# Overlapping the layer-1 input projection with the tail of the shared key/value phase (forget-gate log path) across the sync, scalar, vector and tensor queues

A Trainium2 kernel in raw Bass, reviewed for correctness before it was run.

## The reference

~~~python
import math
import jax, jax.numpy as jnp
from jax import lax
import numpy as np
D_MODEL = 1024
BATCH = 1
SEQ = 512
DEPTH = 2
DEC_BATCH = 8
DEC_SEQ = 1
PAST_LEN = 1024
PAGE_SIZE = 128
N_A = DEPTH // 2
HEAD_DIM = 64
MIX_WIDTH = D_MODEL
MEM_HEADS = 4
MEM_WIDTH = MEM_HEADS * HEAD_DIM
SEQ_WIDTH = MIX_WIDTH - MEM_WIDTH
SSM_GROUP = 16
SSM_GROUPS = SEQ_WIDTH // SSM_GROUP
SSM_STATE = 64
FOX_HEADS = SEQ_WIDTH // HEAD_DIM
N_MEM = 256
D_FF = (11 * D_MODEL) // 4
CONV_W = 3
Q_BLOCK = 128
EPS = 1e-6
NEG_INF = -1e30
EIG_CLIP = -1e-4
ATTN_SCALE = HEAD_DIM ** -0.5
kernel_name = 's5_fox_yoco_decoder_step'
F32 = jnp.float32
def rmsnorm(x, g):
    xf = x.astype(F32)
    y = xf * lax.rsqrt(jnp.mean(xf * xf, axis=-1, keepdims=True) + EPS)
    return y.astype(x.dtype) * g
def s5_discretize(lam_re, lam_im, log_dt, b_re, b_im):
    lr = jnp.minimum(lam_re.astype(F32), EIG_CLIP)
    li = lam_im.astype(F32)
    dt = jnp.exp(log_dt.astype(F32))[:, None]
    mag = jnp.exp(lr * dt)
    ar = mag * jnp.cos(li * dt)
    ai = mag * jnp.sin(li * dt)
    den = lr * lr + li * li
    nr = ar - 1.0
    fr = (nr * lr + ai * li) / den
    fi = (ai * lr - nr * li) / den
    br = b_re.astype(F32)
    bi = b_im.astype(F32)
    bbr = fr[..., None] * br - fi[..., None] * bi
    bbi = fr[..., None] * bi + fi[..., None] * br
    return ar, ai, bbr, bbi
def _ssm_combine(e1, e2):
    a1r, a1i, b1r, b1i = e1
    a2r, a2i, b2r, b2i = e2
    return (a2r * a1r - a2i * a1i, a2r * a1i + a2i * a1r,
            a2r * b1r - a2i * b1i + b2r, a2r * b1i + a2i * b1r + b2i)
def s5_mix(u, h0r, h0i, lam_re, lam_im, log_dt, b_re, b_im, c_re, c_im, d_skip, w_glu, b_glu):
    bsz, t, _ = u.shape
    ar, ai, bbr, bbi = s5_discretize(lam_re, lam_im, log_dt, b_re, b_im)
    uf = u.astype(F32).reshape(bsz, t, SSM_GROUPS, SSM_GROUP)
    bu_r = jnp.einsum('btgc,gpc->btgp', uf, bbr)
    bu_i = jnp.einsum('btgc,gpc->btgp', uf, bbi)
    a_r = jnp.broadcast_to(ar, (1, t) + ar.shape)
    a_i = jnp.broadcast_to(ai, (1, t) + ai.shape)
    pr, pim, hr, hi = lax.associative_scan(_ssm_combine, (a_r, a_i, bu_r, bu_i), axis=1)
    h0r = h0r.astype(F32)[:, None]
    h0i = h0i.astype(F32)[:, None]
    hr = hr + pr * h0r - pim * h0i
    hi = hi + pr * h0i + pim * h0r
    y = (jnp.einsum('btgp,gcp->btgc', hr, c_re.astype(F32))
         - jnp.einsum('btgp,gcp->btgc', hi, c_im.astype(F32)))
    y = y.reshape(bsz, t, SEQ_WIDTH) + d_skip.astype(F32) * u.astype(F32)
    y = jax.nn.gelu(y).astype(u.dtype)
    y = y * jax.nn.sigmoid(y @ w_glu + b_glu)
    return y, hr[:, -1], hi[:, -1]
def mem_kv(mem, g, w):
    kv = rmsnorm(mem, g) @ w
    k, v = jnp.split(kv, 2, axis=-1)
    shape = mem.shape[:2] + (MEM_HEADS, HEAD_DIM)
    return k.reshape(shape), v.reshape(shape)
def mem_attention(q, mk, mv):
    s = jnp.einsum('bthd,bmhd->bhtm', q, mk).astype(F32) * ATTN_SCALE
    p = jax.nn.softmax(s, axis=-1).astype(mv.dtype)
    return jnp.einsum('bhtm,bmhd->bthd', p, mv)
def shared_kv(s, g, w_kv, b_f):
    bsz, t, _ = s.shape
    z = rmsnorm(s, g) @ w_kv
    k = z[..., :SEQ_WIDTH].reshape(bsz, t, FOX_HEADS, HEAD_DIM)
    v = z[..., SEQ_WIDTH:2 * SEQ_WIDTH].reshape(bsz, t, FOX_HEADS, HEAD_DIM)
    logf = jax.nn.log_sigmoid(z[..., 2 * SEQ_WIDTH:].astype(F32) + b_f.astype(F32)).astype(s.dtype)
    return k, v, logf
def fox_block(q, k, v, cq, ck, qpos, kpos):
    s = jnp.einsum('bqhd,bkhd->bhqk', q, k).astype(F32) * ATTN_SCALE
    s = s + jnp.transpose(cq, (0, 2, 1))[..., None] - jnp.transpose(ck, (0, 2, 1))[:, :, None, :]
    mask = kpos[None, :] <= qpos[:, None]
    s = jnp.where(mask, s, NEG_INF)
    p = jax.nn.softmax(s, axis=-1).astype(v.dtype)
    return jnp.einsum('bhqk,bkhd->bqhd', p, v)
def fox_prompt(q, k, v, logf):
    bsz, t, h, dh = q.shape
    nb = t // Q_BLOCK
    c = jnp.cumsum(logf.astype(F32), axis=1)
    qb = q.reshape(bsz, nb, Q_BLOCK, h, dh).swapaxes(0, 1)
    cqb = c.reshape(bsz, nb, Q_BLOCK, h).swapaxes(0, 1)
    pos = jnp.arange(t, dtype=jnp.int32)
    posb = pos.reshape(nb, Q_BLOCK)
    out = lax.map(lambda blk: fox_block(blk[0], k, v, blk[1], c, blk[2], pos), (qb, cqb, posb))
    return out.swapaxes(0, 1).reshape(bsz, t, h, dh)
def fox_sample(q, k_new, v_new, logf_new, k_past, v_past, logf_past):
    k = jnp.concatenate([k_past, k_new.astype(k_past.dtype)], axis=1)
    v = jnp.concatenate([v_past, v_new.astype(v_past.dtype)], axis=1)
    logf = jnp.concatenate([logf_past.astype(F32), logf_new.astype(F32)], axis=1)
    c = jnp.cumsum(logf, axis=1)
    t_new = q.shape[1]
    total = k.shape[1]
    past = total - t_new
    kpos = jnp.arange(total, dtype=jnp.int32)
    return fox_block(q, k, v, c[:, past:], c, kpos[past:], kpos)
def causal_dwconv(u, prev, w, b):
    t = u.shape[1]
    ext = jnp.concatenate([prev.astype(u.dtype), u], axis=1)
    y = ext[:, 0:t] * w[0]
    for j in range(1, CONV_W):
        y = y + ext[:, j:j + t] * w[j]
    return y + b, ext[:, t:]
def conv_ffn(h, w_up, cw, cb, w_down, prev):
    u = h @ w_up
    y, new_prev = causal_dwconv(u, prev, cw, cb)
    g, val = jnp.split(y, 2, axis=-1)
    return (jax.nn.silu(g) * val) @ w_down, new_prev
def run_trunk(x, mem_ks, mem_vs, ssm_r0, ssm_i0, conv_prev, fox_attend, p):
    bsz, t, _ = x.shape
    new_r, new_i, new_conv = [], [], []
    kv_rows = None
    for l in range(DEPTH):
        if l == N_A:
            kv_rows = shared_kv(x, p['kv_norm'], p['w_kv'], p['b_f'])
        h = rmsnorm(x, p['norm_mix_pre'][l])
        z = h @ p['w_in'][l]
        z_seq = z[..., :SEQ_WIDTH]
        q_mem = z[..., SEQ_WIDTH:].reshape(bsz, t, MEM_HEADS, HEAD_DIM)
        if l < N_A:
            seq_out, hr, hi = s5_mix(z_seq, ssm_r0[l], ssm_i0[l], p['lam_re'][l], p['lam_im'][l],
                                     p['log_dt'][l], p['b_re'][l], p['b_im'][l], p['c_re'][l],
                                     p['c_im'][l], p['d_skip'][l], p['w_glu'][l], p['b_glu'][l])
            new_r.append(hr)
            new_i.append(hi)
        else:
            q = z_seq.reshape(bsz, t, FOX_HEADS, HEAD_DIM)
            seq_out = fox_attend(q, kv_rows[0], kv_rows[1], kv_rows[2]).reshape(bsz, t, SEQ_WIDTH)
        mem_out = mem_attention(q_mem, mem_ks[l], mem_vs[l]).reshape(bsz, t, MEM_WIDTH)
        o = jnp.concatenate([seq_out.astype(x.dtype), mem_out.astype(x.dtype)], axis=-1) @ p['w_out'][l]
        x = x + rmsnorm(o, p['norm_mix_post'][l])
        f, cp = conv_ffn(rmsnorm(x, p['norm_ffn_pre'][l]), p['w_up'][l], p['conv_w'][l],
                         p['conv_b'][l], p['w_down'][l], conv_prev[l])
        new_conv.append(cp)
        x = x + rmsnorm(f, p['norm_ffn_post'][l])
    return x, jnp.stack(new_r), jnp.stack(new_i), jnp.stack(new_conv), kv_rows
def setup_inputs(seed: int = 0) -> dict:
    key = jax.random.key(seed)
    ks = iter(jax.random.split(key, 48))
    def nrm(shape, scale):
        return jax.random.normal(next(ks), shape, F32) * scale
    n_pages = PAST_LEN // PAGE_SIZE
    n_used = DEC_BATCH * n_pages
    n_pool = n_used + max(1, n_used // 4)
    f2 = 2 * D_FF
    g, pp, cc = SSM_GROUPS, SSM_STATE, SSM_GROUP
    d = D_MODEL
    out = {}
    out['x_prompt'] = nrm((BATCH, SEQ, d), 1.0)
    out['x_sample'] = nrm((DEC_BATCH, DEC_SEQ, d), 1.0)
    out['state_ssm_re'] = nrm((N_A, DEC_BATCH, g, pp), 0.5)
    out['state_ssm_im'] = nrm((N_A, DEC_BATCH, g, pp), 0.5)
    out['cache_k'] = nrm((n_pool, PAGE_SIZE, FOX_HEADS, HEAD_DIM), 1.0)
    out['cache_v'] = nrm((n_pool, PAGE_SIZE, FOX_HEADS, HEAD_DIM), 1.0)
    out['cache_logf'] = jax.nn.log_sigmoid(nrm((n_pool, PAGE_SIZE, FOX_HEADS), 1.0) + 2.5)
    out['cache_mem_k'] = nrm((DEPTH, DEC_BATCH, N_MEM, MEM_HEADS, HEAD_DIM), 1.0)
    out['cache_mem_v'] = nrm((DEPTH, DEC_BATCH, N_MEM, MEM_HEADS, HEAD_DIM), 1.0)
    out['state_ffn_conv'] = nrm((DEPTH, DEC_BATCH, CONV_W - 1, f2), 1.0)
    out['page_table'] = jax.random.permutation(next(ks), n_pool)[:n_used].reshape(DEC_BATCH, n_pages).astype(jnp.int32)
    out['mem_prompt'] = nrm((BATCH, N_MEM, d), 1.0)
    out['w_in'] = nrm((DEPTH, d, MIX_WIDTH), d ** -0.5)
    out['w_out'] = nrm((DEPTH, MIX_WIDTH, d), MIX_WIDTH ** -0.5)
    out['norm_mix_pre'] = 1.0 + nrm((DEPTH, d), 0.05)
    out['norm_mix_post'] = 1.0 + nrm((DEPTH, d), 0.05)
    out['norm_ffn_pre'] = 1.0 + nrm((DEPTH, d), 0.05)
    out['norm_ffn_post'] = 1.0 + nrm((DEPTH, d), 0.05)
    out['mem_norm'] = 1.0 + nrm((DEPTH, d), 0.05)
    out['w_mem_kv'] = nrm((DEPTH, d, 2 * MEM_WIDTH), d ** -0.5)
    out['lam_re'] = -0.5 + nrm((N_A, g, pp), 0.01)
    out['lam_im'] = math.pi * jnp.arange(pp, dtype=F32) + nrm((N_A, g, pp), 0.01)
    out['log_dt'] = jax.random.uniform(next(ks), (N_A, g), F32, math.log(1e-3), math.log(1e-1))
    out['b_re'] = nrm((N_A, g, pp, cc), (2.0 * cc) ** -0.5)
    out['b_im'] = nrm((N_A, g, pp, cc), (2.0 * cc) ** -0.5)
    out['c_re'] = nrm((N_A, g, cc, pp), 0.5)
    out['c_im'] = nrm((N_A, g, cc, pp), 0.5)
    out['d_skip'] = nrm((N_A, SEQ_WIDTH), 0.5)
    out['w_glu'] = nrm((N_A, SEQ_WIDTH, SEQ_WIDTH), SEQ_WIDTH ** -0.5)
    out['b_glu'] = nrm((N_A, SEQ_WIDTH), 0.01)
    out['kv_norm'] = 1.0 + nrm((d,), 0.05)
    out['w_kv'] = nrm((d, 2 * SEQ_WIDTH + FOX_HEADS), d ** -0.5)
    out['b_f'] = jax.random.uniform(next(ks), (FOX_HEADS,), F32, 1.0, 4.0)
    out['w_up'] = nrm((DEPTH, d, f2), d ** -0.5)
    out['conv_w'] = nrm((DEPTH, CONV_W, f2), CONV_W ** -0.5)
    out['conv_b'] = nrm((DEPTH, f2), 0.01)
    out['w_down'] = nrm((DEPTH, D_FF, d), D_FF ** -0.5)
    return out
def reference(x_prompt, x_sample, state_ssm_re, state_ssm_im, cache_k, cache_v, cache_logf,
              cache_mem_k, cache_mem_v, state_ffn_conv, page_table, mem_prompt,
              w_in, w_out, norm_mix_pre, norm_mix_post, norm_ffn_pre, norm_ffn_post,
              mem_norm, w_mem_kv, lam_re, lam_im, log_dt, b_re, b_im, c_re, c_im, d_skip,
              w_glu, b_glu, kv_norm, w_kv, b_f, w_up, conv_w, conv_b, w_down):
    p = dict(w_in=w_in, w_out=w_out, norm_mix_pre=norm_mix_pre, norm_mix_post=norm_mix_post,
             norm_ffn_pre=norm_ffn_pre, norm_ffn_post=norm_ffn_post, lam_re=lam_re, lam_im=lam_im,
             log_dt=log_dt, b_re=b_re, b_im=b_im, c_re=c_re, c_im=c_im, d_skip=d_skip,
             w_glu=w_glu, b_glu=b_glu, kv_norm=kv_norm, w_kv=w_kv, b_f=b_f, w_up=w_up,
             conv_w=conv_w, conv_b=conv_b, w_down=w_down)
    bp = x_prompt.shape[0]
    mem_pairs = [mem_kv(mem_prompt, mem_norm[l], w_mem_kv[l]) for l in range(DEPTH)]
    p_mem_k = jnp.stack([m[0] for m in mem_pairs])
    p_mem_v = jnp.stack([m[1] for m in mem_pairs])
    zeros_ssm = jnp.zeros((N_A, bp, SSM_GROUPS, SSM_STATE), F32)
    zeros_conv = jnp.zeros((DEPTH, bp, CONV_W - 1, 2 * D_FF), x_prompt.dtype)
    y_prompt, p_ssm_re, p_ssm_im, p_conv, p_kv = run_trunk(
        x_prompt, p_mem_k, p_mem_v, zeros_ssm, zeros_ssm, zeros_conv, fox_prompt, p)
    p_k, p_v, p_logf = p_kv
    bs = x_sample.shape[0]
    k_past = cache_k[page_table].reshape(bs, -1, FOX_HEADS, HEAD_DIM)
    v_past = cache_v[page_table].reshape(bs, -1, FOX_HEADS, HEAD_DIM)
    logf_past = cache_logf[page_table].reshape(bs, -1, FOX_HEADS)
    def fox_attend_sample(q, k_new, v_new, logf_new):
        return fox_sample(q, k_new, v_new, logf_new, k_past, v_past, logf_past)
    y_sample, s_ssm_re, s_ssm_im, s_conv, s_kv = run_trunk(
        x_sample, cache_mem_k, cache_mem_v, state_ssm_re, state_ssm_im, state_ffn_conv,
        fox_attend_sample, p)
    s_k, s_v, s_logf = s_kv
    return (y_prompt, y_sample, p_ssm_re, p_ssm_im, p_k, p_v, p_logf, p_mem_k, p_mem_v, p_conv,
            s_ssm_re, s_ssm_im, s_k, s_v, s_logf, s_conv)
_drawn_inputs = setup_inputs
def setup_inputs(seed=0):
    import zlib
    import numpy as np
    out = dict(_drawn_inputs(seed))
    spreads = {}
    factors = {'lam_re': 4.14, 'b_glu': 8.0, 'conv_b': 4.861}
    for name, (base, spread) in spreads.items():
        noise = np.random.default_rng([zlib.crc32(name.encode()), seed]).standard_normal(out[name].shape)
        drawn = base * np.exp(spread * noise) if base else spread * noise
        out[name] = __import__('jax').numpy.asarray(drawn.astype(out[name].dtype))
    for name, factor in factors.items():
        out[name] = (out[name] * factor).astype(out[name].dtype)
    return out
~~~

## The kernel before

This version passed the check below.

Parts that the change does not touch are left out, as marked.

~~~python
import math
from contextlib import ExitStack
import numpy as np
import concourse.bass as bass
from concourse import mybir
F32 = mybir.dt.float32
F32R = mybir.dt.float32r
I32 = mybir.dt.int32
ALU = mybir.AluOpType
ACT = mybir.ActivationFunctionType
AX = mybir.AxisListType
P = 128
T = 512
NB = 8
NT = T + NB
HALF = ((0, 264), (264, NT))
D = 1024
KD = D // P
DFF = 2816
KF = DFF // P
KH = KF // 2
SEQW = 768
KS = SEQW // P
HEADS = 12
MEMH = 4
DH = 64
NMEM = 256
PAST = 1024
PAGE = 128
PAGES = PAST // PAGE
GROUPS, STATE, CH = 48, 64, 16
PAIRS = GROUPS // 2
CHUNK = 8
NCH = T // CHUNK
THIRDS = 3
TP = PAIRS // THIRDS
TG = GROUPS // THIRDS
EPS = 1e-6
NEG = -1e30
SCALE = DH ** -0.5
TWO_PI = 2 * math.pi
ROUND = 12582912.0
PI_LO = 3.1415925
# ... lines 44 to 111 left out
STEPS = HEADS + 3
DECAY_STEP = HEADS - 1
SOFTMAX_STEP = HEADS
# ... lines 115 to 128 left out
def program(nc, I, O):
    PH, PANELS = phases()
    J, FJ = misc_jobs(), fox_jobs()
    ctx = ExitStack()
    with ctx:
        def sb(name, shape, dt=F32):
            return ctx.enter_context(nc.sbuf_tensor(name, shape, dt))
# ... lines 136 to 267 left out
        PT = [a(f"PT{s}", [P, 1280]) for s in range(2)]
# ... lines 269 to 283 left out
        z_dram = nc.dram_tensor("z_scratch", [SEQW, NT], F32, kind="Internal").ap()
        y_dram = nc.dram_tensor("y_scratch", [SEQW, NT], F32, kind="Internal").ap()
        assert nc.sbuf_base == nc_base
        big = [ctx.enter_context(nc.psum_tensor(f"big{n}", [P, 512], F32)) for n in range(4)]
        misc = [ctx.enter_context(nc.psum_tensor(f"misc{n}", [P, 512], F32)) for n in range(4)]
        def sem(name):
            return ctx.enter_context(nc.semaphore(name))
# ... lines 291 to 296 left out
        S = {}
# ... lines 298 to 318 left out
        OFF = dict(mix_pre=0, mix_post=16, ffn_pre=32, ffn_post=48, mem=64, kv=80, dskip=88, bglu=94)
        def gain(name, k, l=0):
            c = OFF[name] + (l * KD if name not in ("kv", "dskip", "bglu") else 0) + k
            return gains[:, c:c + 1]
        block = ctx.enter_context(nc.Block())
        @block.sync
        def _(sp):
# ... lines 326 to 328 left out
            def store(dst, src, **kw):
                sp.dma_start(dst, src, **kw).then_inc(s_("stored"), 16)
                stores[0] += 1
            def weights(name, src, after=None, start=0, stop=None):
                kb, n, base, _ = PH[name]
                def one(i, q, half):
# ... lines 335 to 389 left out
            bc_load(0)
            weights("win0", cols(I["w_in"][0]))
            for l in range(2):
                sp.wait_ge(s_("memtok_ready"), 4 * (l + 1))
# ... lines 394 to 454 left out
            mem_k(0, mb[0], 1)
            weights("glu", cols(I["w_glu"][0]))
            weights("wout0", cols(I["w_out"][0]), stop=2)
            for b in range(2, NB):
                mem_k(0, mb[0], b)
            weights("wout0", cols(I["w_out"][0]), start=2)
            def conv_out(l, m):
                for a_ in conv_rows(m) if m >= 0 else ():
# ... lines 463 to 467 left out
            def ffn_weights(l):
                for f in range(2):
                    wu = I["w_up"][l].rearrange("(k p) n -> p k n", p=P)
                    def up(i, wu=wu, f=f):
                        it, half = i
                        return wu[:, :, bass.ds(it * P + (f * KH + half * KF) * P, P)]
                    kb, n, base, _ = PH[f"up{l}{f}"]
                    with sp.Fori(0, KH) as it:
                        for half in range(2):
                            slot = (base + half) % 2
                            sp.wait_ge(lo_made, it * 2 + (base + half - 1))
                            sp.dma_start(raw[slot][:, 0:KD, :], up((it, half))).then_inc(raw_loaded[slot], 16)
                    weights(f"down{l}{f}", cols(I["w_down"][l], (f * KH * P, (f + 1) * KH * P)),
                            (lambda i: conv_out(l, i - 4)) if f else None)
                for m in range(4, 8):
                    conv_out(l, m)
                store(O["sample_ffn_conv"][l, :, 0, :], I["state_ffn_conv"][l, :, 1, :])
            ffn_weights(0)
            def store_k(i):
                m = i - 4
                if 0 <= m < 6:
                    sp.wait_ge(s_("ktok_ready"), m + 1)
                    sp.dma_start(O["prompt_k"][0].rearrange("(c p) h d -> p c (h d)", p=P)[:, :, m * P:(m + 1) * P],
                                 ktok[m % 2][:]).then_inc(s_(f"ktok_out{m % 2}"), 16)
            weights("kv", cols(I["w_kv"]), store_k)
            wf = I["w_kv"].rearrange("(k p) n -> p k n", p=P)
            weights("kvf", lambda i: wf[:, :, 2 * SEQW:2 * SEQW + HEADS])
            sp.wait_ge(s_("vtok_ready"), 6)
            for c in range(4):
                store(O["prompt_v"][0, c * P:(c + 1) * P], vtok[:, c, :, 0:DH])
            sp.wait_ge(s_("kvs_ready"), 12)
            store(O["sample_k"].rearrange("b t h d -> (b t) (h d)"), kvs[:, 0, :])
            store(O["sample_v"].rearrange("b t h d -> (b t) (h d)"), kvs[:, 1, :])
            sp.wait_ge(s_("logf_ready"), 2)
            store(O["prompt_logf"][0].rearrange("(c p) h -> p c h", p=P), lft[:, 0:4, :])
            store(O["sample_logf"].rearrange("b t h -> (b t) h"), lfs[:])
            sp.wait_ge(s_("c_ready"), 3)
            load(qh[DH:DH + 1, :, :], lf[:, 2, 0:T], "aug_in")
            load(kh[DH + 1:DH + 2, :, :], lf[:, 0, 0:T], "aug_in")
            weights("win1", cols(I["w_in"][1]))
            sp.wait_ge(panel_done, PH["win1"][2] + 8)
            sp.wait_ge(s_("pages_in"), 16)
            def page_id(n):
                return sp.value_load(pages[0:1, bass.ds(n, 1)], min_val=0, max_val=I["cache_k"].shape[0] - 1)
            def page_loads(cache, b, used=None, count=0):
                for pg in range(PAGES):
                    if used is not None:
                        sp.wait_ge(used, count + pg + 1)
                    load(page[pg][:], cache[bass.ds(page_id(b * PAGES + pg), 1)].rearrange("a t h d -> (a t) (h d)"),
                         f"page_in{pg}")
            page_loads(I["cache_k"], 0)
            for pg in range(PAGES):
                load(logf[:, NB - 1, pg, :], I["cache_logf"][bass.ds(page_id((NB - 1) * PAGES + pg), 1)].rearrange(
                    "a t h -> (a t) h"), "logf_in")
            with sp.Fori(0, NB - 1) as b:
                for pg in range(PAGES):
                    load(logf[:, bass.ds(b, 1), pg, :].rearrange("p a h -> p (a h)"),
                         I["cache_logf"][bass.ds(page_id(b * PAGES + pg), 1)].rearrange("a t h -> (a t) h"), "logf_in")
                page_loads(I["cache_k"], b + 1, s_("k_used"), b * PAGES)
            page_loads(I["cache_v"], 0, s_("k_used"), (NB - 1) * PAGES)
            sp.wait_ge(s_("heads_done"), 1)
            mem_v(1, mb[1])
            mem_k(1, mb[1], 0)
            mem_k(1, mb[1], 1)
            with sp.Fori(0, NB // 2 - 1) as i:
                for half in range(2):
                    page_loads(I["cache_v"], i * 2 + (half + 1), s_("v_used"), i * (2 * PAGES) + half * PAGES)
# ... lines 535 to 538 left out
            sp.wait_ge(s_("fox_done"), 1)
            weights("wout1", cols(I["w_out"][1]))
            ffn_weights(1)
            for a_ in range(2):
# ... lines 543 to 688 left out
        def _(dve):
            own = Own(dve, dve_step)
            do, tell, sync, mark = own.do, own.tell, own.sync, own.mark
            V = dve
# ... lines 693 to 739 left out
            LR, X1, TH, MAG, SN, CS, R8, FR, FI, T0, T1, T2, R1, R2, UR, UI = range(16)
            def cmul(o_r, o_i, a_r, a_i, b_r, b_i, t0, conj=False, neg_i=False):
                tt(o_r, a_r, b_r, ALU.mult)
                tt(t0, a_i, b_i, ALU.mult)
# ... lines 744 to 788 left out
            def s5_factor():
                AR, AI = pw_r[:, :, 1], pw_i[:, :, 1]
# ... lines 791 to 968 left out
            def decode_softmax(s, st, H, pgs, jT, jM, jD, l):
                BH = NB * H
# ... lines 971 to 1036 left out
            for l in range(2):
                base = PH[f"memkv{l}"][2]
                for m in range(4):
                    q = base + m
                    dve.wait_ge(panel_done, q + 1)
                    src = big[2 * (q % 2)][:, 0:NMEM]
                    dst = mem_kT[:, l, m, :] if m < 2 else sq[:, m - 2, 0:NMEM]
# ... lines 1044 to 1053 left out
                if l == 0:
                    small_inputs()
                    s5_angles()
            def pre_norm(name, l):
                for k in range(KD):
                    split_lo(k, x[:, k, :], gain(name, k, l))
# ... lines 1060 to 1063 left out
            def read_panel(q, dst_of, mult=True):
                slot = q % 2
                dve.wait_ge(panel_done, q + 1)
                for n, (c0, c1) in enumerate(HALF):
                    dst, src, r = dst_of(n, c0, c1), big[2 * slot + n][:, 0:c1 - c0], rstd[:, c0:c1]
# ... lines 1069 to 1177 left out
            for m in range(KS):
                q = PH["glu"][2] + m
                dve.wait_ge(panel_done, q + 1)
                do(V.tensor_scalar(gate[:, m, 0:264], big[2 * (q % 2)][:, 0:264], gain("bglu", m), None, ALU.add, ALU.bypass))
                tell(V.tensor_scalar(gate[:, m, 264:NT], big[2 * (q % 2) + 1][:, 0:256], gain("bglu", m), None,
# ... lines 1183 to 1207 left out
            def copy_out(ph, add=None, conv=None):
                for m in range(8):
                    q = PH[ph][2] + m
                    dve.wait_ge(panel_done, q + 1)
                    for n_, (c0, c1) in enumerate(HALF):
                        dst, src = y[:, m, c0:c1], big[2 * (q % 2) + n_][:, 0:c1 - c0]
# ... lines 1214 to 1228 left out
            def ffn(l):
                for f in range(2):
                    _, n, base, _ = PH[f"up{l}{f}"]
                    step0, r = own.n, None
                    K = 10
# ... lines 1234 to 1239 left out
                    with dve.Fori(0, KH) as it:
# ... lines 1241 to 1246 left out
                        for half in range(2):
# ... lines 1248 to 1251 left out
                            uu, yy = uc[half], yc[half]
                            dve.wait_ge(panel_done, q + 1)
                            st(V.tensor_tensor(uu[:, 2:266], big[2 * slot][:, 0:264], rstd[:, 0:264], ALU.mult))
                            V.tensor_tensor(uu[:, 266:2 + NT], big[2 * slot + 1][:, 0:256], rstd[:, 264:NT],
# ... lines 1256 to 1276 left out
                    if f == 0:
                        base = PH[f"down{l}{f}"][2]
                        with dve.Fori(0, 4) as it:
                            for half in range(2):
                                slot = (base + half) % 2
                                dve.wait_ge(panel_done, it * 2 + (base + half + 1))
                                for n_, (c0, c1) in enumerate(HALF):
                                    dst = y[:, bass.ds(it * 2 + half, 1), c0:c1].rearrange("p a t -> p (a t)")
# ... lines 1285 to 1296 left out
            for m in range(12):
                q = PH["kv"][2] + m
                if m:
                    full(dve, ("kvsamp", m - 1))
# ... lines 1301 to 1307 left out
                if m < 6:
                    evac(("kvtok", m), ktok[m % 2][:], bank(("kvtok", m))[:].rearrange("p (c f) -> p c f", c=4))
                else:
                    evac(("kvtok", m), vtok[:, :, 2 * (m - 6):2 * (m - 5), 0:DH],
                         bank(("kvtok", m))[:].rearrange("p (c h d) -> p c h d", c=4, h=2))
                if m == 1:
                    do(V.memset(kh[DH:P, :, :], 0.0))
                elif m == 2:
                    do(V.memset(qh[DH:DH + 2, :, :], 1.0))
                elif m == 3:
                    do(V.memset(kh[DH:DH + 2, :, :], 1.0))
                elif m == 4:
                    do(V.memset(kh[96:97, :, :], 1.0))
                elif m == 5:
                    do(V.memset(vtok[:, :, :, DH:DH + 1], 1.0))
                sync()
                mark(s_("ktok_ready" if m < 6 else "vtok_ready"))
                evac(("kvsamp", m), kvs[:, m // 6, (m % 6) * P:(m % 6 + 1) * P], bank(("kvsamp", m))[0:NB, 0:P])
                sync()
                mark(s_("kvs_ready"))
            q = PH["kvf"][2]
            dve.wait_ge(panel_done, q + 1)
            z_, m_, l_ = lf[:, 0, :], lf[:, 1, :], lf[:, 2, :]
            do(V.tensor_tensor(z_[:, 0:264], big[2 * (q % 2)][0:HEADS, 0:264], rstd[0:HEADS, 0:264], ALU.mult))
            tell(V.tensor_tensor(z_[:, 264:NT], big[2 * (q % 2) + 1][0:HEADS, 0:256], rstd[0:HEADS, 264:NT], ALU.mult),
                 panel_read, q + 1)
            sync()
            dve.wait_ge(s_("bf_in"), 16)
            ts(z_, z_, bf[:, 0:1], None, ALU.add, ALU.bypass)
            ts(m_, z_, -1.0, None, ALU.mult, ALU.bypass)
            tell(V.tensor_tensor(m_, m_, z_, ALU.min), s_("nabs_ready"), 1)
            dve.wait_ge(s_("log_made"), 1)
            tell(V.scalar_tensor_tensor(m_, z_, 0.0, l_, ALU.min, ALU.subtract), s_("lf_ready"), 1)
            sync()
            do(V.memset(z_, 1.0))
            sync()
            do(V.tensor_tensor_scan(l_[:, 0:T], z_[:, 0:T], m_[:, 0:T], 0.0, ALU.mult, ALU.add))
            sync()
            do(V.tensor_scalar(lf[:, 0, 0:T], l_[:, 0:T], -1.0 / SCALE, None, ALU.mult, ALU.bypass))
            sync()
            do(V.tensor_scalar(l_[:, 0:T], l_[:, 0:T], 1.0 / SCALE, None, ALU.mult, ALU.bypass))
            sync()
            for n in range(3):
                mark(s_("c_ready"))
            full(dve, ("logf",))
            do(V.tensor_copy(lft[:, 0:4, :], bank(("logf",))[:, 0:48].rearrange("p (c h) -> p c h", h=HEADS)))
            freed(own, V.tensor_copy(lfs[:], bank(("logf",))[0:NB, 48:60]), ("logf",))
            sync()
            for n in range(2):
                mark(s_("logf_ready"))
            pre_norm("mix_pre", 1)
            for m in range(8):
                q = PH["win1"][2] + m
                slot = q % 2
                dve.wait_ge(panel_done, q + 1)
                if m < 6:
                    for n, (c0, c1) in enumerate(HALF):
                        e1 = min(c1, T)
                        for e in range(2):
                            r = slice(DH * e, DH * e + DH)
                            do(V.tensor_tensor(qh[0:DH, 2 * m + e, c0:e1], big[2 * slot + n][r, 0:e1 - c0],
                                               rstd[r, c0:e1], ALU.mult))
                    tell(V.tensor_tensor(qs[:, m, :], big[2 * slot + 1][:, 248:256], rstd[:, T:NT], ALU.mult),
                         panel_read, q + 1)
                else:
                    do(V.tensor_tensor(y[:, m, 0:264], big[2 * slot][:, 0:264], rstd[:, 0:264], ALU.mult))
                    tell(V.tensor_tensor(y[:, m, 264:NT], big[2 * slot + 1][:, 0:256], rstd[:, 264:NT], ALU.mult),
                         panel_read, q + 1)
            sync()
            mark(s_("q1_ready"))
            for a_ in range(2):
                evac(("qrow", 1, a_), qrow[:, 512 * a_:512 * a_ + 512], bank(("qrow", 1, a_))[0:NB, :])
            sync()
            mark(s_("qrow_ready"))
            dve.wait_ge(panel_done, PH["win1"][2] + 8)
            snew, idneg = fst[0:NB, 7, 0:HEADS], fst[0:NB, 7, 16:16 + NB]
            do(V.memset(sc[:], NEG))
            tt(kvq, kvs[:, 0, :], qrow[:, 0:SEQW], ALU.mult)
# ... lines 1386 to 1393 left out
            def past_decay():
# ... lines 1395 to 1397 left out
                for pg in range(1, PAGES):
                    tt(pre[:, :, pg, :], pre[:, :, pg - 1, :], logf[:, :, pg - 1, :], ALU.add)
                tot = fst[:, 5, 0:BH].rearrange("p (b h) -> p b h", h=HEADS)
                tt(tot, pre[:, :, PAGES - 1, :], logf[:, :, PAGES - 1, :], ALU.add)
                mark(s_("pre_ready"))
                evac(("dtot",), fst[:, 6, 0:BH], bank(("dtot",))[:, 0:BH])
# ... lines 1404 to 1411 left out
            BH = NB * HEADS
            AQ = ((512, ((0, 512, 3),)), (512, ((0, 384, 2), (384, 512, 0))), (256, ((0, 256, 1),)))
# ... lines 1414 to 1500 left out
        def _(act):
            own = Own(act, act_step)
            do, tell, sync, mark = own.do, own.tell, own.sync, own.mark
            A = act
            stat = [0, 0, 0]
            def hi(kb, half_c, it=None):
                slot = half_c % 2
                if it is None:
# ... lines 1509 to 1512 left out
                if it is not None or q >= 2:
                    act.wait_ge(panel_done, q - 1)
                A.activation(w_hi[slot][:, 0:kb, :], raw[slot][:, 0:kb, :], ACT.Copy).then_inc(hi_made, 1)
            def run(name, work=None, ahead=True, started=True):
                kb, n, base, nxt = PH[name]
                work = work or (lambda it, half: None)
# ... lines 1519 to 1550 left out
            def root_x(name):
                root([(("ms", name, n), c0, c1) for n, (c0, c1) in enumerate(HALF)])
            def split_hi(k, src, g=None, cols=slice(0, NT)):
                stat[1] += 1
                o = x_hi[:, k, cols]
# ... lines 1556 to 1578 left out
            squares(KD, lambda k: x[:, k, :], NT, lambda k: None)
            act.wait_ge(panel_done, 8)
            for k in range(KD):
                split_hi(k, x[:, k, :], gain("mix_pre", k, 0))
# ... lines 1583 to 1605 left out
            def z_and_decay():
                act.wait_ge(s_("z_out"), 16 * KS)
                for k in range(KS):
                    do(A.activation(y[:, k, :], y[:, k, :], ACT.Copy, scale=gain("dskip", k)))
                mark(s_("z_scaled"))
                act.wait_ge(s_("s5_params"), 1)
# ... lines 1612 to 1652 left out
            for k in range(KS):
                split_hi(k, y[:, k, 0:T].rearrange("p (j k) -> p k j", j=CHUNK), None, slice(0, T))
                split_hi(k, y[:, k, T:NT], None, slice(T, NT))
            run("glu", started=False)
            act.wait_ge(s_("gate_ready"), 1)
            for m in range(KS):
# ... lines 1659 to 1663 left out
            def y_squares(name):
                base, n0 = PH[name][2], stat[0]
                def work(it, half):
                    act.wait_ge(panel_read, it * 2 + (base + half + 1))
# ... lines 1668 to 1671 left out
            def post(name, post_name, l, nxt, nl):
# ... lines 1673 to 1675 left out
                if nxt is not None:
                    for k in range(KD):
                        act.wait_ge(s_("x_updated"), 8 * (ny[0] - 1) + k + 1)
                        split_hi(k, x[:, k, :], gain(nxt, k, nl))
                        stat[0] += 1
                        tell(A.activation(y[:, k, :], x[:, k, :], ACT.Square), s_("sq_made"), stat[0])
                    root_x(name)
            def ffn(l):
                for f in range(2):
                    base = PH[f"up{l}{f}"][2]
                    done = 22 * l + 11 * f
                    def work(it, half):
# ... lines 1688 to 1691 left out
                                     uu[:, T:T + 2 + NB], ACT.Copy).then_inc(act_step, 1)
                        act.wait_ge(s_("h_made"), it + (done + 1))
                        A.activation(yy[:], uu[:, 2:2 + NT], ACT.Identity,
                                     bias=convw[:, l, bass.ds(it + (f * KH + half * KF + 132), 1)],
                                     scale=convw[:, l, bass.ds(it + (f * KH + half * KF + 88), 1)]
                                     ).then_inc(s_("tap_made"), 1)
                        if half == 1:
                            act.wait_ge(s_("conv_made"), it * 2 + (2 * done + 1))
                            A.activation(sg[:], yc[0][:], ACT.Silu).then_inc(s_("silu_made"), 1)
                    run(f"up{l}{f}", work)
                    run(f"down{l}{f}", y_squares(f"down{l}{f}") if f else None,
                        ahead=(l, f) != (1, 1))
                    own.n += 22
            run("wout0", y_squares("wout0"))
            post("f0", "o", 0, "ffn_pre", 0)
            ffn(0)
            post("x1", "d", 0, "kv", 0)
            def kv_work(m):
                act.wait_ge(s_("kvT_ready"), m + 1)
                if m < 6:
                    do(A.activation(kh[0:DH, 2 * m, :], kvT[0:DH, 0:T], ACT.Copy))
                    tell(A.activation(kh[0:DH, 2 * m + 1, :], kvT[DH:P, 0:T], ACT.Copy), s_("kh_made"), m + 1)
            kb, n, base, _ = PH["kv"]
            for m in range(n):
                if m + 2 <= n:
                    hi(KD, base + m + 2)
                kv_work(m)
            act.wait_ge(s_("nabs_ready"), 1)
            do(A.activation(lf[:, 2, :], lf[:, 1, :], ACT.Exp))
            sync()
            tell(A.activation(lf[:, 2, :], lf[:, 2, :], ACT.Ln, bias=1.0), s_("log_made"), 1)
            act.wait_ge(panel_done, PH["kvf"][2] + 1)
            for k in range(KD):
                split_hi(k, x[:, k, :], gain("mix_pre", k, 1))
            run("win1", ahead=False, started=False)
            for s in range(2):
                act.wait_ge(s_(f"ktok_out{s}"), 48)
            act.wait_ge(s_("stored"), 16 * 19)
            act.wait_ge(s_("aug_in"), 32)
            act.wait_ge(panel_done, PH["win1"][2] + 8)
            for i in range(STEPS):
                if i >= 3:
                    h = i - 3
                    r = slice(DH * (h % 2), DH * (h % 2) + DH)
                    act.wait_ge(s_("o_scaled"), h + 1)
                    tell(A.activation(x_hi[r, h // 2, 0:T], x_out[r, h // 2, 0:T], ACT.Copy), s_("o_rounded"), h + 1)
                if 1 <= i <= HEADS:
                    h, c = i - 1, 0
                    if h >= 2:
                        full(act, ("O", h - 2))
                    for a_ in range(3):
                        w = 256 if a_ == 2 else 512
                        act.wait_ge(s_("t_masked"), 3 * h + a_ + 1)
                        ins = A.activation(PT[h % 2][:, c:c + w], bank(("T", h, a_))[:, 0:w], ACT.Exp, scale=SCALE)
                        freed(own, ins, ("T", h, a_))
                        c += w
                    mark(s_("pt_ready"))
                for b in range(NB):
                    if q_step(b) == i:
                        if b >= 2:
                            act.wait_ge(s_("k_product"), PAGES * (b - 1))
                        for a_ in range(2):
# ... lines 1754 to 1772 left out
            mem_samples(1, mb[1])
            run("wout1", y_squares("wout1"), started=False)
            post("f1", "o", 1, "ffn_pre", 1)
            ffn(1)
# ... lines 1777 to 1785 left out
        def _(pe):
            def kv_turn(m):
                pe.wait_ge(s_("kvT_ready"), m + 1)
                o = take(("kvtok", m))
                for c in range(4):
                    ins = turn(o[:, c * P:c * P + P], kvT[:, c * P:c * P + P], P)
                give(ins, ("kvtok", m))
                give(turn(take(("kvsamp", m))[0:NB, 0:P], kvT[:, T:NT], P), ("kvsamp", m))
            order = {True: 0, False: 0}
            def take(job):
                ring, (o, _, free_, before) = job in J, place(job)
# ... lines 1797 to 1806 left out
            def product(q, slot, kb, rhs, cols, wait_k=None, free=True):
# ... lines 1808 to 1810 left out
                for k in range(kb):
# ... lines 1812 to 1814 left out
                    for n_, (w, r) in enumerate(((w_hi, xh), (w_hi, xl), (w_lo, xh))):
                        for b_, (c0, c1) in enumerate(cols):
                            ins = pe.matmul(big[2 * slot + b_][:, 0:c1 - c0], w[slot][:, k, :], r[:, c0:c1],
                                            start=(k == 0 and n_ == 0), stop=(k == kb - 1 and n_ == 2))
                ins.then_inc(panel_done, 1)
            xs_ = lambda k: (x_hi[:, k, :], x_lo[:, k, :])
            def phase(name, rhs=xs_, cols=HALF, wait_k=None, then=None):
                kb, n, base, _ = PH[name]
                peel = 2 if wait_k is not None else 0
                if base < 2 or n <= 2:
                    peel = n
                for i in range(peel):
                    product(base + i, (base + i) % 2, kb, rhs, cols, wait_k if i == 0 else None, base + i >= 2)
                if then is not None:
                    then()
                if n > peel:
                    with pe.Fori(0, (n - peel) // 2) as it:
# ... lines 1832 to 1834 left out
            nsplit = [0]
            def x_split(k):
                pe.wait_ge(s_("xlo_made"), nsplit[0] + k + 1)
            nsums = [0]
# ... lines 1839 to 1844 left out
            def stats_x(name):
                stats([(("ms", name, n), c0, c1) for n, (c0, c1) in enumerate(HALF)])
            def turn(o, src, n):
                return pe.transpose(o, src, ident[0:n, 0:n])
            pe.wait_ge(s_("consts"), 1)
# ... lines 1850 to 1911 left out
            stats_x("x0")
            phase("win0", wait_k=x_split)
            nsplit[0] += KD
            pe.wait_ge(s_("h0_in"), 64)
# ... lines 1916 to 1919 left out
            W = NCH + NB
# ... lines 1921 to 1989 left out
            def q_rows(l):
                for a_ in range(0 if l else 1, 2):
                    job = ("qrow", l, a_)
                    o = take(job)
                    for n in range(0 if l else 2, 4):
                        k = 4 * a_ + n
                        src = y[:, k, T:NT] if (k >= 6 or l == 0) else qs[:, k, :]
                        ins = turn(o[0:NB, n * P:n * P + P], src, P)
                    give(ins, job)
            def mem_head(l, m, h):
# ... lines 2000 to 2016 left out
                for a_ in range(2):
# ... lines 2018 to 2020 left out
                    for kc in range(2):
                        for qq in range(2):
                            ins = turn(o[:, (2 * kc + qq) * P:(2 * kc + qq + 1) * P],
                                       m["p"][:, a_, qq, kc * P:kc * P + P], P)
                    give(ins, job)
# ... lines 2026 to 2052 left out
            nsplit[0] += 2 * KS
            phase("glu")
            for h in range(1, MEMH):
                mem_head(0, mb[0], h)
# ... lines 2057 to 2059 left out
            pe.wait_ge(s_("mem_done"), 1)
            phase("wout0")
            def ffn(l):
                for f in range(2):
                    phase(f"up{l}{f}", wait_k=x_split if f == 0 else None,
                          then=(lambda: stats_x(f"f{l}")) if f == 0 else None)
                    if f == 0:
                        nsplit[0] += KD
                    h_half = lambda k: (h_hi[:, k, :], h_lo[:, k, :])
                    h_made = lambda k, f=f: pe.wait_ge(s_("h_made"), 2 + 22 * l + 11 * f + k)
                    if f == 0:
                        phase(f"down{l}{f}", h_half, wait_k=h_made)
                        continue
                    kb, n, base, _ = PH[f"down{l}{f}"]
                    for m in range(n):
                        product(base + m, (base + m) % 2, kb, h_half, HALF, h_made if m == 0 else None)
                        if m == 0:
                            pe.wait_ge(s_("tap_made"), 44 * (l + 1))
                        for a_ in conv_rows(m):
                            o = take(("cout", l, a_))
                            for n_ in range(4):
                                ins = turn(o[0:2 + NB, n_ * P:n_ * P + P], newconv[:, 4 * a_ + n_, :], P)
                            give(ins, ("cout", l, a_))
            stats_x("o0")
            ffn(0)
            stats_x("d0")
            kb, n, base, _ = PH["kv"]
            for m in range(n):
                product(base + m, (base + m) % 2, kb, xs_, HALF, x_split if m == 0 else None)
                if m == 1:
                    stats_x("x1")
                if m:
                    kv_turn(m - 1)
            nsplit[0] += KD
            kv_turn(11)
            q = PH["kvf"][2]
            pe.wait_ge(lo_made, q + 1)
            pe.wait_ge(panel_read, q - 1)
            for k in range(KD):
                for n_, (w, r_) in enumerate(((w_hi, x_hi), (w_hi, x_lo), (w_lo, x_hi))):
                    for b_, (c0, c1) in enumerate(HALF):
                        ins = pe.matmul(big[2 * (q % 2) + b_][:, 0:c1 - c0], w[q % 2][:, k, :], r_[:, k, c0:c1],
                                        start=(k == 0 and n_ == 0), stop=(k == KD - 1 and n_ == 2))
            ins.then_inc(panel_done, 1)
            pe.wait_ge(s_("lf_ready"), 1)
            job = ("logf",)
            o = take(job)
            for c in range(4):
                turn(o[:, 12 * c:12 * c + 12], lf[:, 1, c * P:c * P + P], HEADS)
            give(turn(o[0:NB, 48:60], lf[:, 1, T:NT], HEADS), job)
            phase("win1", wait_k=x_split)
            nsplit[0] += KD
            pe.wait_ge(s_("aug_in"), 32)
            pe.wait_ge(s_("q1_ready"), 1)
            pe.wait_ge(s_("kh_made"), 6)
            pe.wait_ge(s_("vtok_ready"), 6)
            q_rows(1)
            pe.wait_ge(panel_read, PH["win1"][2] + 8)
            all_read(misc_free, J[("mS", 1, 0, 0)])
            BH = NB * HEADS
            AQ = (((3, 0, 512),), ((2, 0, 384), (0, 384, 128)), ((1, 0, 256),))
            AK = (((0, 0, 512),), ((1, 0, 384), (3, 384, 128)), ((2, 0, 256),))
            PT_AT = (0, 512, 1024, 896)
            for i in range(STEPS):
                if i < HEADS:
                    for a_ in range(3):
                        o = take(("S", i, a_))
                        for qi, c, n in AQ[a_]:
                            ins = pe.matmul(o[:, c:c + n], qh[0:DH + 2, i, qi * P:qi * P + P], kh[0:DH + 2, i, 0:n],
                                            start=True, stop=True)
                        give(ins, ("S", i, a_))
                if i >= 3:
                    h = i - 3
                    o = take(("R", h))
                    pe.wait_ge(s_("rinv_ready"), h + 1)
                    r = slice(DH * (h % 2), DH * (h % 2) + DH)
                    give(pe.matmul(o[r, :], ones[0:1, 0:DH], rinv[:], start=True, stop=True), ("R", h))
                if 1 <= i <= HEADS:
# ... lines 2138 to 2152 left out
                if i == DECAY_STEP:
                    pe.wait_ge(s_("pre_ready"), 1)
                    o = take(("dtot",))
                    pe.matmul(o[:, 0:BH], ones[:], fst[:, 5, 0:BH], start=True, stop=False)
                    give(pe.matmul(o[:, 0:BH], ones[0:NB, :], lmask[:].rearrange("r b h -> r (b h)"), start=False,
                                   stop=True), ("dtot",))
                    for a_ in range(2):
                        o = take(("dc", a_))
                        bs = slice(4 * a_, 4 * a_ + 4)
                        pe.matmul(o[:, 0:384], tri[:], logf[:, bs].rearrange("p b g h -> p (b g h)"), start=True,
                                  stop=False)
                        give(pe.matmul(o[:, 0:384], ones[:], pre[:, bs].rearrange("p b g h -> p (b g h)"),
                                       start=False, stop=True), ("dc", a_))
                if i < HEADS:
                    o = take(("M", i))
# ... lines 2168 to 2184 left out
            def pv(b):
# ... lines 2186 to 2188 left out
                for pg in range(PAGES):
                    pe.wait_ge(s_(f"page_in{pg}"), 16 * (NB + b + 1))
                    for a_ in range(2):
                        ins = pe.matmul(o[a_][0:HEADS, 0:384], sc[:, b, pg, :], page[pg][:, 384 * a_:384 * a_ + 384],
                                        start=(pg == 0), stop=False)
                    ins.then_inc(s_("v_used"), 1)
                for a_ in range(2):
                    ins = pe.matmul(o[a_][0:HEADS, 0:384], sc[0:NB, b, PAGES, :], kvs[:, 1, 384 * a_:384 * a_ + 384],
                                    start=False, stop=True)
                ins.then_inc(s_("pv_done"), 1)
            def pv_sum(b):
# ... lines 2200 to 2209 left out
            pe.wait_ge(s_("mem_done"), 2)
            phase("wout1")
            stats_x("o1")
            ffn(1)
            stats_x("d1")
            for a_ in range(2):
                pe.wait_ge(s_("x_updated"), 24 + 4 * a_ + 4)
                for c in range(5):
                    o = take(("yT", c, a_))
                    for n in range(4):
                        k = 4 * a_ + n
                        if c < 4:
                            ins = turn(o[:, n * P:n * P + P], x[:, k, c * P:c * P + P], P)
                        else:
                            ins = turn(o[0:NB, n * P:n * P + P], x[:, k, T:NT], P)
                    give(ins, ("yT", c, a_))
OUTS = [
# ... lines 2227 to 2235 left out
def kernel(**inputs):
# ... lines 2237 to 2240 left out
    for name, a in inputs.items():
        a = np.ascontiguousarray(a)
        arrays[f"in_{name}"] = a
        ins[name] = nc.dram_tensor(f"in_{name}", a.shape, mybir.dt.from_np(a.dtype), kind="ExternalInput").ap()
    for name, shape in OUTS:
        outs[name] = nc.dram_tensor(f"out_{name}", shape, F32, kind="ExternalOutput").ap()
# ... lines 2247 to 2250 left out
~~~

## The change

The forget-gate chain between the `kvf` panel and the `win1` projection used to run with the tensor engine idle: bias, exp, log, transposes and the cumulative sum all came before any `win1` work. The change fetches the `win1` weights straight after `kvf`, rounds the first two panels early, and splits x into its high and low parts before the log chain. The tensor engine then runs the first two `win1` panels while the vector and scalar engines compute the log gates. The log-gate transposes move to the gap after those two peeled panels.

~~~diff
--- before.py
+++ after.py
@@ -491,8 +491,9 @@
                                  ktok[m % 2][:]).then_inc(s_(f"ktok_out{m % 2}"), 16)
             weights("kv", cols(I["w_kv"]), store_k)
             wf = I["w_kv"].rearrange("(k p) n -> p k n", p=P)
             weights("kvf", lambda i: wf[:, :, 2 * SEQW:2 * SEQW + HEADS])
+            weights("win1", cols(I["w_in"][1]))
             sp.wait_ge(s_("vtok_ready"), 6)
             for c in range(4):
                 store(O["prompt_v"][0, c * P:(c + 1) * P], vtok[:, c, :, 0:DH])
             sp.wait_ge(s_("kvs_ready"), 12)
@@ -503,9 +504,8 @@
             store(O["sample_logf"].rearrange("b t h -> (b t) h"), lfs[:])
             sp.wait_ge(s_("c_ready"), 3)
             load(qh[DH:DH + 1, :, :], lf[:, 2, 0:T], "aug_in")
             load(kh[DH + 1:DH + 2, :, :], lf[:, 0, 0:T], "aug_in")
-            weights("win1", cols(I["w_in"][1]))
             sp.wait_ge(panel_done, PH["win1"][2] + 8)
             sp.wait_ge(s_("pages_in"), 16)
             def page_id(n):
                 return sp.value_load(pages[0:1, bass.ds(n, 1)], min_val=0, max_val=I["cache_k"].shape[0] - 1)
@@ -1331,8 +1331,9 @@
             do(V.tensor_tensor(z_[:, 0:264], big[2 * (q % 2)][0:HEADS, 0:264], rstd[0:HEADS, 0:264], ALU.mult))
             tell(V.tensor_tensor(z_[:, 264:NT], big[2 * (q % 2) + 1][0:HEADS, 0:256], rstd[0:HEADS, 264:NT], ALU.mult),
                  panel_read, q + 1)
             sync()
+            pre_norm("mix_pre", 1)
             dve.wait_ge(s_("bf_in"), 16)
             ts(z_, z_, bf[:, 0:1], None, ALU.add, ALU.bypass)
             ts(m_, z_, -1.0, None, ALU.mult, ALU.bypass)
             tell(V.tensor_tensor(m_, m_, z_, ALU.min), s_("nabs_ready"), 1)
@@ -1354,9 +1355,8 @@
             freed(own, V.tensor_copy(lfs[:], bank(("logf",))[0:NB, 48:60]), ("logf",))
             sync()
             for n in range(2):
                 mark(s_("logf_ready"))
-            pre_norm("mix_pre", 1)
             for m in range(8):
                 q = PH["win1"][2] + m
                 slot = q % 2
                 dve.wait_ge(panel_done, q + 1)
@@ -1715,16 +1715,18 @@
             for m in range(n):
                 if m + 2 <= n:
                     hi(KD, base + m + 2)
                 kv_work(m)
+            hi(KD, PH["win1"][2])
+            hi(KD, PH["win1"][2] + 1)
+            act.wait_ge(panel_done, PH["kvf"][2] + 1)
+            for k in range(KD):
+                split_hi(k, x[:, k, :], gain("mix_pre", k, 1))
             act.wait_ge(s_("nabs_ready"), 1)
             do(A.activation(lf[:, 2, :], lf[:, 1, :], ACT.Exp))
             sync()
             tell(A.activation(lf[:, 2, :], lf[:, 2, :], ACT.Ln, bias=1.0), s_("log_made"), 1)
-            act.wait_ge(panel_done, PH["kvf"][2] + 1)
-            for k in range(KD):
-                split_hi(k, x[:, k, :], gain("mix_pre", k, 1))
-            run("win1", ahead=False, started=False)
+            run("win1", ahead=False)
             for s in range(2):
                 act.wait_ge(s_(f"ktok_out{s}"), 48)
             act.wait_ge(s_("stored"), 16 * 19)
             act.wait_ge(s_("aug_in"), 32)
@@ -2100,15 +2102,16 @@
                     for b_, (c0, c1) in enumerate(HALF):
                         ins = pe.matmul(big[2 * (q % 2) + b_][:, 0:c1 - c0], w[q % 2][:, k, :], r_[:, k, c0:c1],
                                         start=(k == 0 and n_ == 0), stop=(k == KD - 1 and n_ == 2))
             ins.then_inc(panel_done, 1)
-            pe.wait_ge(s_("lf_ready"), 1)
-            job = ("logf",)
-            o = take(job)
-            for c in range(4):
-                turn(o[:, 12 * c:12 * c + 12], lf[:, 1, c * P:c * P + P], HEADS)
-            give(turn(o[0:NB, 48:60], lf[:, 1, T:NT], HEADS), job)
-            phase("win1", wait_k=x_split)
+            def logf_turn():
+                pe.wait_ge(s_("lf_ready"), 1)
+                job = ("logf",)
+                o = take(job)
+                for c in range(4):
+                    turn(o[:, 12 * c:12 * c + 12], lf[:, 1, c * P:c * P + P], HEADS)
+                give(turn(o[0:NB, 48:60], lf[:, 1, T:NT], HEADS), job)
+            phase("win1", wait_k=x_split, then=logf_turn)
             nsplit[0] += KD
             pe.wait_ge(s_("aug_in"), 32)
             pe.wait_ge(s_("q1_ready"), 1)
             pe.wait_ge(s_("kh_made"), 6)
~~~

## The check

The check is the build for the chip, then a run in the instruction-level simulator with its race detector on. The run must end, and the outputs must be finite and agree with the reference within bounds. The ways it can end:

A. it passes
B. a data race: two accesses to the same memory (SBUF, PSUM or DRAM) that nothing orders, a PSUM bank conflict among them
C. a semaphore race: a wait that different increments can meet, or an increment or clear that is not ordered with a wait and can change what the wait sees
D. deadlock or hang: instructions wait on each other for ever, whether the build finds the cycle, the simulator stops, or the run times out
E. NaN or inf turns up in an output or on the way
F. wrong values: finite, but they differ from the reference by more than the check allows
G. a read of memory that was never written or still holds another tile's data, or an access out of bounds
H. the build refuses the kernel: no space, an operand or instruction that the hardware rules do not allow, or a check of the builder such as low-precision accumulation
I. the chip stops the program with an error

## The review, before the run

The change reorders work on four in-order queues, so a wait cycle is the first risk. Buffers touched earlier than before come second.

**Weight pipeline.** Let F be the index of the `kvf` panel, so `win1` starts at F+1.
- Each raw load of panel q waits `lo_made` >= q-1, judging by the form visible in `ffn_weights`. Panel F+1 therefore needs the low part of F-1, and panel F+2 needs that of F.
- The scalar engine has already made the high part of F in the kv loop. At m=10, `if m + 2 <= n: hi(KD, base + m + 2)` reaches base+12, which is F.
- The new `hi(KD, PH["win1"][2])` waits `panel_done` >= F, and the next one waits F+1. Both are reachable because PE runs `kvf` without anything that follows on the scalar queue.

**Count of high parts.** Two are made by hand, then `run("win1", ahead=False)` with `started=True`. The kv loop starts at base+2 after a preceding run with `ahead`, so "started" means two panels are already made. `run("down11")` already uses started with no ahead. Six more give eight.

**Scalar against vector.** The vector engine's `pre_norm("mix_pre", 1)` needs `split_hi`. That now precedes the `nabs_ready` wait on the scalar queue, and its own wait is only for `panel_done` F+1. The vector engine then posts `nabs_ready`, the scalar engine posts `log_made`, and the vector engine posts `lf_ready`. Had only the vector queue been reordered, this would be a cycle; both were.

**Tensor engine.**
- The peeled products of F+1 and F+2 need `panel_read` >= F and F+1. The second is posted by the `z_` read, before `pre_norm`.
- `logf_turn` then waits `lf_ready`, which needs no `win1` panel to be read.
- Panel F+3 needs `panel_read` F+2, posted after `full(dve, ("logf",))`. The transposes have been issued by then, because `then` runs before the Fori.
- If the transposes had stayed after the whole phase, the engines would lock. They do not.

**Sync queue.** The value, log and `aug_in` transfers now follow all eight `win1` loads. The last load waits for the low part of F+6, so it needs several panels read by the vector engine. None of those reads waits for `stored` or `aug_in`. PE waits `aug_in` 32 and the scalar engine waits `stored` 16*19 only after `win1`. Store order and count are unchanged.

**x_hi and x_lo.** Their last reader is the `kvf` matmul group. Both writers wait `panel_done` F+1 first. PE waits per k through `x_split`, and `nsplit` still advances by KD in the same places.

**lf.** `sync()` completes `z_` before `pre_norm`, and the chain of `ts`, `nabs_ready`, `log_made` and `lf_ready` is unchanged. The delayed `aug_in` reads of `lf` rows 0 and 2 are still protected: later scalar work waits `aug_in`, and the vector engine's work after the row evacuation follows PE's `aug_in` wait. The `win1` writes to `qh[0:DH]` are on other partitions than the `aug_in` row.

**Late stores.** `vtok`, `kvs`, `lft` and `lfs` are read later by DMA. In the shown code the window contains vector writes to `qh`, `qs` and `y`. The earlier version had no wait on `stored` for these stores before those writes either, so a new alias is unlikely there.

**PSUM.** `("logf",)` is still taken after the kv jobs and before `("qrow", 1, …)`, so the ring order holds. The `big` banks stay guarded by `panel_read`.

**Numerics.** The same operations run on the same operands. `rstd` is shared by kv and `win1` and is not rewritten between them.

**Least trusted place.** It is the hidden Pool program that makes `lo_made`. PE's `logf_turn` now depends on the low parts of F+1 and F+2. A Pool wait on `logf_ready` between `kvf` and `win1` would close a cycle. A hidden overlay of `raw` or `w_hi` on the log buffers is the other unseen risk. The waits on `ktok_out`, `stored` and `aug_in` fit an overlay under `PT` instead.

Chances: A 86%, B 5%, C 1%, D 5%, E 0.5%, F 1%, G 0.5%, H 0.5%, I 0.5%.

Forecast: A

## The result

The version passed the check.

## Which parts matter

Each of these was run through the same check:

- the change without its part at lines 495 to 495 (from `sp.wait_ge(s_("vtok_ready"), 6)`) of the kernel before: deadlocked ("DeadlockException: Deadlock detected! / simulate(): machine quiescent with 18 timeline(s) still parked — deadlock: /   core 0 I-11255: parked on SemWait { wait: SyncWait { sync_type: semaphore, id: 103, ant_name: Some("lo_made"), wait_mode: sem_ge_imm, wait_value: Some(104), wait_reg: None }, receive_overhead_ns: 12 }")
- the change without its part at lines 1719 to 1719 (from `act.wait_ge(s_("nabs_ready"), 1)`) of the kernel before: deadlocked ("DeadlockException: Deadlock detected! / simulate(): machine quiescent with 21 timeline(s) still parked — deadlock: /   core 0 I-11271: parked on SemWait { wait: SyncWait { sync_type: semaphore, id: 103, ant_name: Some("lo_made"), wait_mode: sem_ge_imm, wait_value: Some(104), wait_reg: None }, receive_overhead_ns: 12 }")
- the change without its part at lines 1723 to 2110 (from `act.wait_ge(panel_done, PH["kvf"][2] + 1)`) of the kernel before: failed with a data race ("RaceCondition: Single-core race (core 0) / READ(raw1) without proper synchronization with prior op WRITE(raw1) that updates raw_loaded1 to 848, but this READ only waited on raw_loaded1 >= 832. The prior op is SDMA packets on HWDGE queue of SP (qSPDynamicHW) engines 0,1,2,3,4,5,6,7,8,9,10,11,12,13,14,15 (#291 on engine 0). / Prior Instruction I-639 :  SP DMACopy out=[dt.float32@raw1_set:[[1408, 128], [128, 8], [1, 128]], R64[SP_bcreg0_lo:SP_bcreg0_hi]] in=[dt.float32@in_w_in_set:R[SP_tmp_637][[1024, 128], [131072, 8], [1, 128]], R64[SP_bcreg0_lo:SP_bcreg0")

## Why

**Numbering.** `phases()` is left out, so these numbers are inferred. Counting the visible phases with the memory panels first gives 4+4 for `memkv`, 8 for `win0`, 6 for `glu`, 8 for `wout0`, 22+8+22+8 for the first ffn and 12 for `kv`. That puts `kvf` at panel 102 and `win1` at 103 to 110. The tool text agrees. A write that takes `raw_loaded1` to 848 is the 53rd load of slot 1, which is panel 105, and 832 is panel 103. `lo_made` 104 means that panel 103 has its low part.

**Weights.** `sp` now runs `weights("win1", cols(I["w_in"][1]))` before the waits on `vtok_ready`, `kvs_ready`, `logf_ready` and `c_ready`. In PE's order, the products of panels 103 and 104 come first, then `logf_turn`, then the Fori. `logf_ready` is marked by the vector engine after `full(dve, ("logf",))`, so after those two products. The loads of 103 and 104 must therefore come before the `logf_ready` wait on `sp`.

The run without the part at line 495 deadlocked on `lo_made` 104. Its printed range covers only the inserted call, so the old call stays deleted and panel 103 would never be loaded. Keeping the call at its old place would close the cycle just described (not run).

**High parts and splits on the scalar engine.** In the new order, the scalar engine makes the high parts of 103 and 104, waits `act.wait_ge(panel_done, PH["kvf"][2] + 1)`, splits x, and only then waits `nabs_ready`. The vector engine runs `pre_norm("mix_pre", 1)` before it posts `nabs_ready`.

The run without the part at line 1719 has no `hi` for 103 or 104 and no `split_hi`, while the vector engine's `pre_norm` stays early. It deadlocked, again on `lo_made` 104. By the code, PE's product of 103 and `sp`'s load of 105 both need that value. The printed wait has `sem_ge_imm` and `wait_reg: None`, which fits PE's peeled product of 103, while `sp`'s load of 105 is issued inside a Fori with a value that depends on the loop.

**No second conversion.** `run("win1", ahead=False)` relies on the two hand-made panels. The run without lines 1723 to 2110 keeps those two calls and restores `started=False` and a second x split. It also restores the old PE order. It raced: a read of `raw1` waited only for 832 while the write to 848 was unordered. That fits panel 103 being read again while panel 105 was loading over it. The reading instruction is not in the printed text.

**Tensor engine and PSUM.** The product of 104 reuses the `big` banks of `kvf`. The vector engine's `z_` read posts `panel_read` 103 before `pre_norm`, so it does not wait for the log chain. Panel 105 needs `panel_read` 104, which is posted after the log evacuation, and `then=logf_turn` has issued the transposes by then. Placing them after the whole phase would close a cycle (not run).

**x_hi and x_lo.** Their last earlier reader is the `kvf` group, and the scalar and vector engines both wait for its `panel_done` before their `split_hi` and `split_lo` overwrite them. PE takes each k through `x_split`, and `nsplit` advances by KD at the same places as before.

**Log buffers.** The `lf` chain keeps its own waits: `nabs_ready`, `log_made`, `lf_ready`. The `aug_in` loads are issued later, but `sp` still waits `c_ready`, and both PE and the scalar engine still wait for 32. The passing run, with the race detector on, reported no unordered access there.

**Not settled.** The vector engine's `pre_norm` move, the removal of the later `weights` call and the PE move were not each left out alone. With the sync, vector and scalar changes in place, the old PE order looks workable and would only lose the overlap (not run). No timing is shown, so the gain is unmeasured.

## On a chip

The pass shows nothing about the time saved. The Trainium skill's page "TensorE: Matmul & The Clock Gate" says that an idle window of about 3.4 µs returns the array to half clock, so filling the gap may help, but nothing shown measures it. Whether the order also holds under the chip's own DMA and engine timing rests on the semaphores in the code, and no chip run is shown.

## The review in hindsight

The forecast was right. Two steps decided it. The first was the count of high parts: `"started" means two panels are already made`, so two by hand plus six give eight. The run that put `started=False` back beside the hand-made panels raced on `raw1`, which fits that count.

The second was tracing the four queues against one another, with "If the transposes had stayed after the whole phase, the engines would lock" worked out from `panel_read` F+2.

One argument was left short. The sync-queue paragraph shows that the early loads do not wait for the later stores. It does not say that the loads had to move: `logf_ready` now follows two `win1` products, so if the loads of those two panels came after that wait, they could never be issued. The order of `sp.wait_ge(s_("logf_ready"), 2)`, `phase("win1", wait_k=x_split, then=logf_turn)` and `full(dve, ("logf",))` shows it.

## What to carry to other kernels

When work is moved earlier on one in-order queue, check whether its producers on every other queue have to move as well, and list for each queue what stands before and after it. Here leaving out the inserted sync-queue call or the inserted scalar-queue lines alone, so that the `win1` loads or the first two high parts and the x split were missing altogether, ended in a deadlock on the same `lo_made` value; the same work kept at its old place was not run.
When a prologue takes over the first trips of a loop helper, the helper's flag must say so. Repeating those trips reads a buffer that the next load may already be overwriting, and here the race detector reported a read of `raw1` that was not ordered with such a load.
